# A change to a kernel

A Trainium2 kernel in raw Bass. Each change is traced through the code before it is run; then its result is given, and at the end why.

## The inputs

From the reference program:

~~~python
D_MODEL = 1024
BATCH = 1
SEQ = 512
DEPTH = 1
N_META = 16
CHUNK = 128
ROPE_BASE = 10000.0
EPS = 1e-6
MLA_HEADS = 8
MLA_Q_LORA = 384
MLA_KV_LORA = 256
MLA_NOPE = 64
MLA_ROPE = 32
MLA_V = 64
MLA_QK = MLA_NOPE + MLA_ROPE
RET_HEADS = 8
RET_DK = 64
RET_DV = 128
PEER_HEADS = 8
PEER_NKEYS = 128
PEER_EXPERTS = PEER_NKEYS * PEER_NKEYS
PEER_DQ = 128
PEER_TOPK = 16
PEER_BLOCK = 256
IN_SIZES = (MLA_Q_LORA, MLA_KV_LORA, MLA_ROPE, RET_HEADS * RET_DK, RET_HEADS * RET_DK,
            RET_HEADS * RET_DV, RET_HEADS * RET_DV, D_MODEL, D_MODEL)
IN_WIDTH = sum(IN_SIZES)
POOL_WINDOWS = (2, 4, 8, 16)
POOL_GROUPS = len(POOL_WINDOWS)
POOL_WIDTH = D_MODEL // 2
POOL_GW = POOL_WIDTH // POOL_GROUPS
N_HEADS = 16
HEAD_DIM = 64
N_KV_GROUPS = 2
HPG = N_HEADS // N_KV_GROUPS
NSA_WIDTH = N_HEADS * HEAD_DIM
KV_WIDTH = N_KV_GROUPS * HEAD_DIM
CMP_LEN = 32
CMP_STRIDE = 16
CMP_HIDDEN = 256
SEL_BLOCK = 64
N_SEL = 16
WINDOW = 512
Q_BLOCK = 64
SEL_BONUS = 1e4
NEG_INF = -1e30
def setup_inputs(seed=0):
    out = dict(first_inputs(seed))
    for name, value in second_inputs(seed + 1).items():
        if name != "x":
            out[name + "_2"] = value
    return out
def setup_inputs(seed=0):
    import zlib
    import numpy as np
    out = dict(_drawn_inputs(seed))
    spreads = {}
    factors = {'g_q_lora': 7.112,
     'g_kv_lora': 6.195,
     'g_qk_q': 7.521,
     'g_qk_k': 6.839,
     'g_ret_gn': 24.659,
     'pe_k_2': 57.013,
     'pe_v_2': 36.078,
     'g_ffn': 7.332,
     'norm_mix_2': 7.263,
     'pool_scale_2': 4.249,
     'w_ck1_2': 5.246,
     'w_ck2_2': 5.031,
     'norm_mlp_2': 3.056}
    for name, (base, spread) in spreads.items():
        noise = np.random.default_rng([zlib.crc32(name.encode()), seed]).standard_normal(out[name].shape)
        drawn = base * np.exp(spread * noise) if base else spread * noise
        out[name] = __import__('jax').numpy.asarray(drawn.astype(out[name].dtype))
    for name, factor in factors.items():
        out[name] = (out[name] * factor).astype(out[name].dtype)
    return out
~~~

## The kernel

This version passes the check below. Parts that the changes do not touch are left out, as marked.

~~~python
from contextlib import ExitStack
import numpy as np
import concourse.bass as bass
from concourse import mybir
F32 = mybir.dt.float32
U32 = mybir.dt.uint32
ALU = mybir.AluOpType
ACT = mybir.ActivationFunctionType
AX_X = mybir.AxisListType.X
P = 128
D = 1024
S = 512
NT = S // P
META = 16
L = META + S
KT = D // P
EPS = 1e-6
NEG = -1e30
LOWEST = -3.0e38
Q_LORA, KV_LORA, MH, NOPE, MROPE, MV = 384, 256, 8, 64, 32, 64
QK = NOPE + MROPE
RH, RDK, RDV = 8, 64, 128
PH, PK, TOPK = 8, 128, 16
PICKS = PH * TOPK
C_Q, C_KV, C_RQ, C_RK = 0, Q_LORA, Q_LORA + KV_LORA + MROPE, Q_LORA + KV_LORA + MROPE + RH * RDK
C_RV = C_RK + RH * RDK
# ... lines 27 to 32 stand in the diff
HPG = NH // NG
KVW = NG * HD
CMP_LEN, CMP_STRIDE, CMP_HID = 32, 16, 256
NCMP = S // CMP_STRIDE - CMP_LEN // CMP_STRIDE + 1
WINDOW, SEL_BLOCK, N_SEL = 512, 64, 16
D_FF = 4 * D
E_Q = POOL_W
E_KC = E_Q + NH * HD
E_KS = E_KC + 2 * KVW
E_GN = E_KS + 4 * KVW
E_GM = E_GN + 3 * NH
# ... lines 44 to 50 stand in the diff
PAD = 16
def constants():
    def rope(pos, half):
        inv = (10000.0 ** (-np.arange(half, dtype=np.float32) / half)).astype(np.float32)
        ang = (np.asarray(pos, np.float32)[:, None] * inv[None]).astype(np.float32)
        return np.stack([np.cos(ang), np.sin(ang)], 1).astype(np.float32)
    def tiles(a, tiles_with_meta):
        out = np.zeros((P, NT + tiles_with_meta) + a.shape[1:], np.float32)
        if tiles_with_meta:
            out[:META, 0] = a[:META]
            a = a[META:]
        out[:, tiles_with_meta:] = a.reshape((NT, P) + a.shape[1:]).swapaxes(0, 1)
        return out
    r = np.arange(P)
    gamma = 1.0 - 2.0 ** (-5.0 - np.arange(RH))
    steps = np.arange(L)[None, :] - r[:, None]
    decay = np.where(steps[:, None] >= 0, gamma[None, :, None] ** np.maximum(steps, 0)[:, None] * RDK ** -0.5, 0.0)
    t = np.arange(S)
    ends = np.arange(NCMP) * CMP_STRIDE + CMP_LEN - 1
    seen = (ends[None] <= t[:, None]).astype(np.float32)
    counts = np.stack([1.0 / np.minimum(np.arange(PAD) + 1, w) for w in WINDOWS])
    c = {
        "identity": np.eye(P),
        "rope_mla": tiles(rope(np.arange(L), MROPE // 2), 1),
        "rope_ret": tiles(rope(np.arange(L), RDK // 2), 1),
        "rope_nsa": tiles(rope(t, HD // 2), 0),
        "rope_cmp": rope(ends, HD // 2),
        "decay": decay,
        "causal": np.where(r[None, :] <= r[:, None], 0.0, NEG),
        "cmp_bias": tiles(np.where(seen > 0, 0.0, NEG), 0),
        "cmp_seen": tiles(seen, 0),
        "inv_count": np.broadcast_to(counts[None], (P,) + counts.shape),
        "iota": np.broadcast_to(np.arange(TOPK)[None], (P, TOPK)),
    }
    return {k: np.ascontiguousarray(v, dtype=np.float32) for k, v in c.items()}
class Core:
    def __init__(self, nc):
        self.nc = nc
        self.w = self.picks = self.psum = self.h = self.identity = self.gain = self.semaphore = None
class Item:
    def __init__(self, q, keys, columns, biases, blocks, seen, gates, out, add):
        self.q, self.keys, self.columns, self.biases = q, keys, columns, biases
        self.blocks, self.seen, self.gates, self.out, self.add = blocks, seen, gates, out, add
def linker(eng, sem):
    count = [0]
    def link(ins):
        count[0] += 1
        ins.then_inc(sem, 1)
        eng.wait_ge(sem, count[0])
    return link
def weight_plan(a):
    def cols(w, c0, n, kt=KT, k0=0):
        return w.rearrange("(k p) n -> p k n", p=P)[:, k0:k0 + kt, c0:c0 + n]
    plan = [("cq", cols(a["w_in"], C_Q, Q_LORA), NT), ("ckv", cols(a["w_in"], C_KV, KV_LORA + MROPE), NT + 1)]
    plan += [(("uq", b), cols(a["w_uq"], 384 * b, 384, 3), NT) for b in range(2)]
    plan += [(("ukv", b), cols(a["w_ukv"], 512 * b, 512, 2), NT + 1) for b in range(2)]
# ... lines 107 to 121 stand in the diff
        second += [(("q", b), cols(a["w_in2"], E_Q + 512 * b, 512), n) for b in range(2)]
        second += [("kcvc", a["w_kcvc"].rearrange("(k p) n -> p k n", p=P), 4), ("kv", cols(a["w_in2"], E_KS, 512), n),
                   ("gn", cols(a["w_in2"], E_GN, 3 * NH), n)]
        second += [("ck1", a["w_ck1"], 2), ("cv1", a["w_cv1"], 2)]
        for b in range(2):
            second += [(("ga", b), cols(a["w_in2"], E_GM + 512 * b, 512), 4), (("yp", b), cols(a["w_proj_pool"], 512 * b, 512, 4), 4),
                       (("gb", b), cols(a["w_in2"], E_GM + D + 512 * b, 512), 4), (("yn", b), cols(a["w_proj_nsa"], 512 * b, 512), 4)]
        second += [(("out", b), cols(a["w_out"], 512 * b, 512), n) for b in range(2)]
        second += [(("ff1", b), cols(a["w_ff1"], 512 * b, 512), 4) for b in range(D_FF // 512)]
        second += [(("ff2", b, k), cols(a["w_ff2"], 512 * b, 512, KT, KT * k), n) for b in range(2) for k in range(4)]
        plan += [((name, half), view, products) for name, view, products in second]
    return plan
class Weights:
    def __init__(self, nc, ctx, plan):
        self.nc, self.plan = nc, plan
        self.ring = ctx.enter_context(nc.sbuf_tensor("weight_ring", [P, RING, SLAB], F32))
        self.landed = [ctx.enter_context(nc.semaphore(f"slab_landed{r}")) for r in range(RING)]
        self.products_done = ctx.enter_context(nc.semaphore("products_done"))
        self.number = {name: i for i, (name, _, _) in enumerate(plan)}
        self.products = [0]
        for _, _, n in plan:
            self.products.append(self.products[-1] + n)
        self.loaded = 0
    def view(self, name):
        i = self.number[name]
        _, kt, n = self.plan[i][1].shape
        return self.ring[:, i % RING, 0:kt * n].rearrange("p (k n) -> p k n", k=kt)
    def load_through(self, sp, name):
        last = -1 if name is None else self.number[name]
        while self.loaded < min(last + 1 + RING, len(self.plan)):
            i = self.loaded
            if i >= RING:
                sp.wait_ge(self.products_done, self.products[i - RING + 1])
            sp.dma_start(self.view(self.plan[i][0]), self.plan[i][1]).then_inc(self.landed[i % RING], 16)
            self.loaded += 1
    def arrived(self, pe, name):
        i = self.number[name]
        pe.wait_ge(self.landed[i % RING], 16 * (i // RING + 1))
    def product(self, name, j):
        return self.products[self.number[name]] + j + 1
class Picks:
    def __init__(self, g, ctx, peer_u, peer_v, expert, gates, shares):
        nc, self.g = g.nc, g
        sb = lambda name, shape: ctx.enter_context(nc.sbuf_tensor(f"picks_{name}", shape, F32))
        self.expert, self.gates, self.x, self.shares = expert, gates, None, shares
        self.rows = sb("rows", [P, GATHERS, D])
        self.product = sb("product", [P, D])
        self.dots, self.active, self.weight = (sb(x, [P, PICKS]) for x in ("dots", "active", "weight"))
        self.landed = [ctx.enter_context(nc.semaphore(f"picks_landed{r}")) for r in range(GATHERS)]
        self.rows_used = ctx.enter_context(nc.semaphore("picks_rows_used"))
# ... lines 172 to 177 stand in the diff
        self.weight_ready = ctx.enter_context(nc.semaphore("picks_weight_ready"))
    def share(self, tag, turns):
        self.first, self.last = self.last, self.last + self.shares.get(tag, 0)
        self.turn, self.turns = 0, turns
# ... lines 182 to 188 stand in the diff
                pool.wait_ge(self.rows_used, n - GATHERS + 1)
            pool.indirect_dma_start(
                out=self.rows[:, n % GATHERS, :], out_offset=None, in_=table,
                in_offset=bass.IndirectOffsetOnAxis(ap=self.expert[:, t, k:k + 1], axis=0),
            ).then_inc(self.landed[n % GATHERS], 16)
            self.issued += 1
    def after(self, turn):
        return self.first + (self.last - self.first) * min(turn, self.turns) // self.turns
    def activate(self, act, turn=None):
        for t in range(NT):
            dots_end = (2 * t + 1) * PICKS
            if (turn is None and self.last == dots_end) or (
                    turn is not None and self.after(turn - 1) < dots_end <= self.after(turn)):
                act.wait_ge(self.rows_used, dots_end)
                self.g.nc.scalar.activation(self.active[:], self.dots[:], ACT.Gelu).then_inc(self.active_ready, 1)
    def make_weights(self, dve, t):
        dve.wait_ge(self.active_ready, t + 1)
        if t:
            dve.wait_ge(self.rows_used, 2 * t * PICKS)
        self.g.nc.vector.tensor_tensor(self.weight[:], self.active[:], self.gates[:, t, :],
                                       ALU.mult).then_inc(self.weight_ready, 1)
        dve.wait_ge(self.weight_ready, t + 1)
        self.weights = t + 1
    def use(self, dve):
        nc = self.g.nc
        self.turn += 1
        while self.used < self.after(self.turn):
            n = self.used
            t, table, k = self.steps[n]
            if table is not self.peer_u and self.weights == t:
                self.make_weights(dve, t)
            row = self.rows[:, n % GATHERS, :]
            dve.wait_ge(self.landed[n % GATHERS], 16 * (n // GATHERS + 1))
            if n:
                dve.wait_ge(self.rows_used, n)
            if table is self.peer_u:
                ins = nc.vector.tensor_tensor_reduce(out=self.product[:], in0=row, in1=self.x[t], scale=1.0, scalar=0.0,
                                                     op0=ALU.mult, op1=ALU.add, accum_out=self.dots[:, k:k + 1])
            else:
                h = self.g.h[:, t, :]
                ins = nc.vector.scalar_tensor_tensor(out=h, in0=row, scalar=self.weight[:, k:k + 1], in1=h, op0=ALU.mult,
                                                     op1=ALU.add)
            ins.then_inc(self.rows_used, 1)
            self.used += 1
def row_tile(t):
    return (META, slice(0, META)) if t == 0 else (P, slice(META + P * (t - 1), META + P * t))
def evacuations(owners, n):
    return owners[:n + 1].count(owners[n])
def token_major(g, name, t, xT, columns, rows):
    w = g.w.view(name)
    return (name, t, rows, w.shape[2], [(xT[:, k, columns], w[:, k, :]) for k in range(w.shape[1])])
def feature_major(g, name, j, xT, columns):
    w = g.w.view(name)
    return (name, j, P, columns.stop - columns.start,
            [(w[:, k, P * j:P * j + P], xT[:, k, columns]) for k in range(w.shape[1])])
def multiply(g, pe, products, owners, drained):
    for n, (name, j, rows, cols, pairs) in enumerate(products):
        if j == 0:
            g.w.arrived(pe, name)
        if n >= BANKS:
            pe.wait_ge(drained[owners[n - BANKS]], evacuations(owners, n - BANKS))
        for k, (lhsT, rhs) in enumerate(pairs):
            mm = g.nc.tensor.matmul(g.psum[0:rows, n % BANKS, 0:cols], lhsT, rhs, start=(k == 0),
                                    stop=(k == len(pairs) - 1))
        mm.then_inc(g.w.products_done, 1)
def product_stage(g, tag, products, outputs, last_slab, functions=None, ropes=None, loads=()):
    nc = g.nc
    functions = functions or [None] * len(products)
    owners = ["act" if functions[n] or ropes or n % 2 else "dve" for n in range(len(products))]
    with ExitStack() as ctx:
        drained = {e: g.semaphore(f"{tag}_drained_{e}") for e in ("act", "dve")}
        s_link, s_loaded = g.semaphore(f"{tag}_link"), g.semaphore(f"{tag}_loaded")
        if ropes:
            width = max(int(np.prod(src.shape[1:])) for _, (_, src, _) in ropes)
            tmp = [ctx.enter_context(nc.sbuf_tensor(f"{tag}_tmp{i}", [P, width], F32)) for i in range(2)]
# ... lines 264 to 284 left out
        def _(act):
            for n, (name, j, _, _, _) in enumerate(products):
# ... lines 287 to 292 left out
        def _(dve):
            for n, (name, j, _, _, _) in enumerate(products):
# ... lines 295 to 304 left out
def residual_stage(g, tag, names, xT, tiles, last_slab):
    nc = g.nc
    n_tiles = tiles[1] - tiles[0]
    products = [token_major(g, names[b], t, xT, slice(P * t, P * t + P), P) for b in range(2) for t in range(n_tiles)]
    with ExitStack() as ctx:
        drained = {"dve": g.semaphore(f"{tag}_drained")}
        g.picks.share(tag, len(products))
        block = ctx.enter_context(nc.Block())
        @block.gpsimd
        def _(pool):
            g.picks.issue(pool)
        @block.sync
        def _(sp):
            g.w.load_through(sp, last_slab)
        @block.tensor
        def _(pe):
            multiply(g, pe, products, ["dve"] * len(products), drained)
        @block.vector
        def _(dve):
            for n, (name, t, rows, cols, _) in enumerate(products):
                b = n // n_tiles
                h = g.h[:, tiles[0] + t, 512 * b:512 * b + 512]
                g.picks.use(dve)
                dve.wait_ge(g.w.products_done, g.w.product(name, t))
                nc.vector.tensor_tensor(h, h, g.psum[:, n % BANKS, :], ALU.add).then_inc(drained["dve"], 1)
def norm_stage(g, tag, sources, width, outT=None, gain_columns=None, token_out=None, gain_rows=None, loads=None,
# ... lines 331 to 333 left out
    with ExitStack() as ctx:
# ... lines 335 to 361 left out
        def _(act):
# ... lines 363 to 365 left out
            for t, (src, rows, _) in enumerate(sources):
# ... lines 367 to 384 left out
        def _(dve):
# ... lines 386 to 391 left out
            for t, (src, rows, _) in enumerate(sources):
# ... lines 393 to 405 left out
        if outT is not None:
            @block.tensor
            def _(pe):
                for t, (_, rows, _) in enumerate(sources):
# ... lines 410 to 416 left out
def turn_stage(g, tag, sources, rows_out, scale=1.0):
    nc = g.nc
    with ExitStack() as ctx:
# ... lines 420 to 429 left out
        def _(pe):
            for n, (blocks, rows, _) in enumerate(sources):
                if n >= BANKS:
                    pe.wait_ge(s_drained[n % 2], (n - BANKS) // 2 + 1)
                for c, src in enumerate(blocks):
# ... lines 435 to 438 left out
        def _(act):
            for n, (blocks, rows, dst) in enumerate(sources):
# ... lines 441 to 444 left out
        def _(dve):
            for n, (blocks, rows, dst) in enumerate(sources):
# ... lines 447 to 452 left out
    rows, heads, _, half = shape
# ... lines 454 to 476 left out
def mla_qk_stage(g, q, k, k_pe, q_gain, k_gain, rope_table, hnT, gateT, last_slab):
    nc = g.nc
    products = [feature_major(g, ("rg", b), j, hnT, slice(META, L)) for b in range(2) for j in range(4)]
    assert len(products) <= BANKS
    with ExitStack() as ctx:
# ... lines 482 to 504 left out
        def _(act):
            act.wait_ge(s_mean, 1)
            nc.scalar.activation(root[:], mean[:], ACT.Sqrt).then_inc(s_root, 1)
            for i, (name, j, _, _, _) in enumerate(products):
# ... lines 509 to 511 left out
        def _(dve):
            link = linker(dve, s_link)
            link(nc.vector.memset(sums[:], 1.0))
            for i, (x, roped, _, _) in enumerate(units):
# ... lines 516 to 522 left out
            for i, (x, roped, gain, t) in enumerate(units):
# ... lines 524 to 530 left out
def attention_stage(g, tag, items, head_dim, group, buffers=None):
# ... lines 532 to 535 left out
    lag, late = (2, 3) if depth == 4 else (1, 2)
# ... lines 537 to 539 left out
    with ExitStack() as ctx:
# ... lines 541 to 566 left out
        def _(pe):
            for i in range(n_items + late):
# ... lines 569 to 578 left out
                if i >= late:
                    j, it = i - late, items[i - late]
# ... lines 581 to 583 left out
                    for m, (_, keys, v) in enumerate(it.blocks):
# ... lines 585 to 587 left out
                if lag <= i < n_items + lag:
# ... lines 589 to 596 left out
                    for m, (col, keys, _) in enumerate(it.blocks):
# ... lines 598 to 600 left out
        def _(act):
            for i in range(n_items + lag):
# ... lines 603 to 609 left out
                if i >= lag:
# ... lines 611 to 615 left out
                    full = [m for m, b in enumerate(blocks) if m < 4 and b[1] == P]
                    if full:
                        ins = nc.scalar.copy(probsT[:, j % 2, 0:P * len(full)], g.psum[:, 4 + j % 2, 0:P * len(full)])
                    for m, (_, keys, _) in enumerate(blocks):
# ... lines 620 to 624 left out
        def _(dve):
            link = linker(dve, s_link)
            for i in range(n_items + late + 1):
# ... lines 628 to 638 left out
                if i >= late + 1:
                    j, it = i - late - 1, items[i - late - 1]
# ... lines 641 to 659 left out
def retention_stage(g, rqT, rkT, rv, decay, y, decayed, last_slab):
    nc = g.nc
    n_m = NT + 1
    with ExitStack() as ctx:
# ... lines 664 to 670 left out
        def _(pe):
            for h in range(RH + 1):
                if h < RH:
                    part = slice(RDK * (h % 2), RDK * (h % 2) + RDK)
# ... lines 675 to 759 left out
def merge_stage(g, tag, half, names, gate_input, gate_columns, inputs, mergedT):
    nc = g.nc
    gate_a, prod_a, gate_b, prod_b = names
    products, owners = [], []
    width = gate_columns.stop - gate_columns.start
    for b in range(2):
        for gate, prod, (x, columns) in ((gate_a, prod_a, inputs[0]), (gate_b, prod_b, inputs[1])):
            products += [feature_major(g, ((gate, b), half), j, gate_input, gate_columns) for j in range(4)]
            products += [feature_major(g, ((prod, b), half), j, x, columns) for j in range(4)]
            owners += ["act"] * 4 + ["dve"] * 4
    with ExitStack() as ctx:
# ... lines 771 to 786 left out
        def _(act):
            done = 0
            for n, (name, j, _, _, _) in enumerate(products):
# ... lines 790 to 798 left out
        def _(dve):
            done = 0
            for n, (name, j, _, _, _) in enumerate(products):
# ... lines 802 to 804 left out
                out = mergedT[:, 4 * (n // 16) + j, :]
# ... lines 806 to 814 left out
def peer_select_stage(g, tag, t, columns, pqT, keysT, iota, expert, gates):
    nc = g.nc
    with ExitStack() as ctx:
        sb = lambda name, shape, dt=F32: ctx.enter_context(nc.sbuf_tensor(f"{tag}_{name}", shape, dt))
        sem = lambda name: g.semaphore(f"{tag}_{name}")
        scratch = sb("scratch", [P, 2 * PH * PK])
        rest = scratch[:].rearrange("p (n k) -> p n k", n=2 * PH)
        best = sb("best", [P, PH, 2, TOPK])
        at = sb("at", [P, PH, 2, TOPK], U32)
        at_f = sb("at_f", [P, PH, 2, TOPK])
        cand = sb("cand", [P, PH, TOPK, TOPK])
        cand_rest = scratch[:].rearrange("p (h k) -> p h k", h=PH)
        top, pick = sb("top", [P, PH, TOPK]), sb("pick", [P, PH, TOPK], U32)
        part, part_f = sb("part", [P, 2, PH, TOPK], U32), sb("part_f", [P, 2, PH, TOPK])
        equal = scratch[:].rearrange("p (h a b) -> p h a b", h=PH, a=TOPK)
        number = sb("number", [P, 2, PH, TOPK])
        over, weight = sb("over", [P, PH, TOPK]), sb("weight", [P, PH, TOPK])
        total, inverse = sb("total", [P, PH]), sb("inverse", [P, PH])
        s_scores, s_over, s_exp, s_link = (sem(x) for x in ("scores", "over_ready", "exp", "link"))
        g.picks.share(tag, 4 * 3 * PH)
# ... lines 835 to 842 left out
        def _(pe):
            for h in range(PH):
                for half in range(2):
                    rows = slice(64 * half, 64 * half + 64)
                    mm = nc.tensor.matmul(scores(2 * h + half), pqT[rows, h, columns], keysT[rows, :],
# ... lines 848 to 854 left out
        def _(dve):
# ... lines 856 to 875 left out
            top16([(best[:, h, half, :], at[:, h, half, :], scores(2 * h + half), rest[:, 2 * h + half, :])
                   for h in range(PH) for half in range(2)])
            nc.vector.tensor_copy(at_f[:], at[:])
            link(nc.vector.tensor_tensor(cand[:], best[:, :, 0, :].unsqueeze(3).to_broadcast([P, PH, TOPK, TOPK]),
                                         best[:, :, 1, :].unsqueeze(2).to_broadcast([P, PH, TOPK, TOPK]), ALU.add))
            top16([(top[:, h, :], pick[:, h, :], cand[:, h].rearrange("p a b -> p (a b)"), cand_rest[:, h, :])
                   for h in range(PH)])
            nc.vector.tensor_tensor(over[:], top[:], top[:, :, 0:1].to_broadcast([P, PH, TOPK]),
# ... lines 884 to 887 left out
            for half in range(2):
                shape = [P, PH, TOPK, TOPK]
# ... lines 890 to 900 left out
            link(nc.vector.tensor_tensor(gates[:, t, :].rearrange("p (h k) -> p h k", h=PH), weight[:],
                                         inverse[:].unsqueeze(2).to_broadcast([P, PH, TOPK]), ALU.mult))
# ... lines 903 to 911 left out
def compress_input_stage(g, tag, h2T, half, pe_table, kc, last_slab):
    nc = g.nc
    first, last = (P * t // CMP_STRIDE for t in HALVES[half])
    name = ("kcvc", half)
    products = [feature_major(g, name, j, h2T, slice(0, CMP_STRIDE * (last - first))) for j in range(4)]
    with ExitStack() as ctx:
# ... lines 918 to 930 left out
        def _(dve):
            for j in range(4):
                dve.wait_ge(g.w.products_done, g.w.product(name, j))
                for part in range(2):
                    rows = slice(HD * part, HD * part + HD)
                    n0, n1 = max(first - part, 0), min(last - part, NCMP)
# ... lines 937 to 943 left out
def compress_stage(g, tag, half, n, kc, w2, rope_cmp, k_cmpT, v_cmp, last_slab):
    nc = g.nc
    with ExitStack() as ctx:
# ... lines 947 to 962 left out
        def _(pe):
            for x, name in enumerate((("ck1", half), ("cv1", half))):
                g.w.arrived(pe, name)
                w1 = g.w.view(name)
# ... lines 967 to 986 left out
        def _(act):
            for x, name in enumerate((("ck1", half), ("cv1", half))):
# ... lines 989 to 993 left out
        def _(dve):
# ... lines 995 to 998 left out
            view = lambda x: x[:].rearrange("p (h a b) -> p h a b", h=NG, a=2)
            rope(nc, link, view(k_roped), view(k_tok), rope_cmp, tmp)
# ... lines 1001 to 1011 left out
    width = hi - lo
# ... lines 1013 to 1058 left out
def mlp_up_stage(g, tag, half, h2T, aT, last_slab):
    nc = g.nc
    n_slabs = D_FF // 512
    width = P * (HALVES[half][1] - HALVES[half][0])
    products = [feature_major(g, (("ff1", b), half), j, h2T, slice(0, width)) for b in range(n_slabs) for j in range(4)]
    with ExitStack() as ctx:
# ... lines 1065 to 1079 left out
        def _(act):
            for n, (name, j, _, _, _) in enumerate(products):
# ... lines 1082 to 1092 left out
def mlp_down_stage(g, tag, half, aT, last_slab):
    nc = g.nc
    groups = D_FF // P // KT
    first, last = HALVES[half]
    n_tiles = last - first
    with ExitStack() as ctx:
# ... lines 1099 to 1108 left out
        def _(pe):
            for b in range(2):
                for k in range(groups):
                    name = (("ff2", b, k), half)
                    g.w.arrived(pe, name)
                    w = g.w.view(name)
# ... lines 1115 to 1137 left out
def build(nc, a):
    with ExitStack() as whole:
        g = Core(nc)
        alloc = lambda ctx, name, shape, dt=F32: ctx.enter_context(nc.sbuf_tensor(name, shape, dt))
# ... lines 1142 to 1163 left out
        expert, gates = alloc(whole, "expert", [P, NT, PICKS], U32), alloc(whole, "gates_sb", [P, NT, PICKS])
        late_x = alloc(whole, "xn_late", [P, 2, D])
        g.picks = Picks(g, whole, a["peer_u"], a["peer_v"], expert, gates, SHARES)
# ... lines 1167 to 1171 left out
        with ExitStack() as first:
            hnT = alloc(first, "hnT", [P, KT, L])
# ... lines 1174 to 1176 left out
            with ExitStack() as s:
# ... lines 1178 to 1181 left out
                norm_stage(g, "n1", sources, D, outT=hnT, gain_columns=g.gain["g_mix"], loads=loads)
            with ExitStack() as mla:
# ... lines 1184 to 1186 left out
                with ExitStack() as s:
# ... lines 1188 to 1194 left out
                    with ExitStack() as lat:
                        cq, cqT = lend(ynT, [P, NT, Q_LORA]), lend(ynT, [P, 3, S], NT * Q_LORA)
                        ckvT = lend(g.picks.rows, [P, 2, L], (2 * NT + 1) * MH * QK)
                        products = [token_major(g, "cq", t, hnT, row_tile(t + 1)[1], P) for t in range(NT)]
                        outputs = [cq[:, t, :] for t in range(NT)]
                        for t in range(NT + 1):
                            rows, columns = row_tile(t)
                            products.append(token_major(g, "ckv", t, hnT, columns, rows))
                            outputs.append(ckv[0:rows, t, :])
                        product_stage(g, "lat", products, outputs, "ckv")
                        norm_stage(g, "nq", [(cq[:, t, :], P, slice(P * t, P * t + P)) for t in range(NT)], Q_LORA,
                                   outT=cqT, gain_columns=g.gain["g_q_lora"])
                        norm_stage(g, "nkv", [(ckv[0:row_tile(t)[0], t, 0:KV_LORA],) + row_tile(t) for t in range(NT + 1)],
                                   KV_LORA, outT=ckvT, gain_columns=g.gain["g_kv_lora"])
                        products, outputs = [], []
                        for b in range(2):
                            for t in range(NT):
                                products.append(token_major(g, ("uq", b), t, cqT, slice(P * t, P * t + P), P))
                                outputs.append(q[:, t, 384 * b:384 * b + 384])
                        for b in range(2):
                            for t in range(NT + 1):
                                rows, columns = row_tile(t)
                                products.append(token_major(g, ("ukv", b), t, ckvT, columns, rows))
                                heads = slice(4 * b, 4 * b + 4)
                                keys = k_heads[0:rows, t, :].rearrange("p (h d) -> p h d", h=MH)[:, heads, 0:NOPE]
                                vals = v[0:rows, t, :].rearrange("p (h d) -> p h d", h=MH)[:, heads, :]
                                outputs.append([(keys, lambda x: x.rearrange("p (h d) -> p h d", h=4)[:, :, 0:NOPE]),
                                                (vals, lambda x: x.rearrange("p (h d) -> p h d", h=4)[:, :, NOPE:])])
                        product_stage(g, "up", products, outputs, ("ukv", 1), loads=tables)
                    mla_qk_stage(g, q, k_heads, ckv[:, :, KV_LORA:], q_gain, k_gain, table, hnT, ynT, ("rg", 1))
                    sources = []
                    for t in range(NT):
                        for h0 in (0, 4):
                            sources.append(([q[:, t, QK * h:QK * h + QK] for h in range(h0, h0 + 4)], P,
                                            qT[:, h0:h0 + 4, P * t:P * t + P]))
                    turn_stage(g, "tq", sources, QK, scale=QK ** -0.5)
                    sources = []
                    for t in range(NT + 1):
                        rows, columns = row_tile(t)
                        for h0 in (0, 4):
                            sources.append(([k_heads[0:rows, t, QK * h:QK * h + QK] for h in range(h0, h0 + 4)], rows,
                                            kT[:, h0:h0 + 4, columns]))
                    turn_stage(g, "tk", sources, QK)
                items = []
                for t in range(NT):
                    for h in range(MH):
                        lo = 512 - P * (t + 1)
                        vh = v[:, :, MV * h:MV * h + MV]
                        items.append(Item(
                            q=qT[:, h, P * t:P * t + P], columns=(lo, 512 + META),
                            keys=[(kT[:, h, META:META + P * (t + 1)], lo), (kT[:, h, 0:META], 512)],
                            biases=[(causal[:], 512 - P)], seen=None, gates=None, add=False,
                            blocks=[(lo + P * m, P, vh[:, m + 1, :]) for m in range(t + 1)] + [(512, META, vh[0:META, 0, :])],
                            out=o_tok[:, t, MV * h:MV * h + MV]))
                attention_stage(g, "ma", items, MV, 2, (lend(g.picks.rows, [P, 2, S + META]),
                                                        lend(g.picks.rows, [P, 2, 5 * P], 2 * (S + META))))
            clear_semaphores()
            with ExitStack() as ret:
                rqT, rkT = lend(late_x, [P, RH // 2, S]), alloc(ret, "rkT", [P, RH // 2, L])
                rv = alloc(ret, "rv", [P, NT + 1, RH * RDV])
                rq, rk = lend(g.picks.rows, [P, NT, RH * RDK]), lend(g.picks.rows, [P, NT + 1, RH * RDK], NT * RH * RDK)
                decay = alloc(ret, "decay_sb", [P, RH, L])
                products, outputs, ropes = [], [], []
                for name, dst, c0 in (("rq", rq, 0), ("rk", rk, 0), (("rv", 0), rv, 0), (("rv", 1), rv, 512)):
                    for t in range(NT if name == "rq" else NT + 1):
                        i = t + 1 if name == "rq" else t
                        rows, columns = row_tile(i)
                        products.append(token_major(g, name, t, hnT, columns, rows))
                        outputs.append(dst[0:rows, t, c0:c0 + 512])
                        if name in ("rq", "rk"):
                            view = dst[0:rows, t, :].rearrange("p (h a b) -> p h a b", h=RH, a=2)
                            ropes.append((len(products) - 1, (view, view, ret_table[0:rows, i, :, :])))
                product_stage(g, "rp", products, outputs, ("rv", 1), ropes=ropes, loads=[(decay[:], a["decay"])])
                sources = [([rq[:, t, P * c:P * c + P] for c in range(4)], P, rqT[:, :, P * t:P * t + P])
                           for t in range(NT)]
                for t in range(NT + 1):
                    rows, columns = row_tile(t)
                    sources.append(([rk[0:rows, t, P * c:P * c + P] for c in range(4)], rows, rkT[:, :, columns]))
                turn_stage(g, "tr", sources, P)
                y = lend(g.picks.rows, [P, RH, NT * RDV])
                retention_stage(g, rqT, rkT, rv, decay, y, lend(g.picks.rows, [P, 2, RET_WIDTH], RH * NT * RDV), ("rv", 1))
                group_norm_stage(g, y, g.gain["g_ret_gn"], ynT)
            g_ffn = alloc(first, "g_ffn_sb", [P, D])
            keysT, iota = alloc(first, "keysT_sb", [P, PK]), alloc(first, "iota_sb", [P, TOPK])
# ... lines 1279 to 1311 stand in the diff
            kT, kv = alloc(second, "nsa_kT", [HD, 4, S]), alloc(second, "nsa_kv", [P, NT, 512])
            kc = alloc(second, "kc", [P, 2, NG, S])
            k_cmpT, v_cmp = alloc(second, "k_cmpT", [HD, NG, NCMP]), alloc(second, "v_cmp", [NCMP, NG * HD])
            pe_table = alloc(second, "pe_sb", [P, 2, CMP_STRIDE])
            w_pool, w2 = alloc(second, "w_pool_sb", [P, 4, P]), alloc(second, "w2_sb", [P, 2, 2, HD])
            table = alloc(second, "rope_nsa_sb", [P, NT, 2, HD // 2])
            table_cmp = alloc(second, "rope_cmp_sb", [NCMP, 2, HD // 2])
            causal, inv_count = alloc(second, "causal2_sb", [P, P]), alloc(second, "inv_count_sb", [P, 4, PAD])
            bias, seen = alloc(second, "cmp_bias_sb", [P, NT, NCMP]), alloc(second, "cmp_seen_sb", [P, NT, NCMP])
            load_stage(g, "nsa", [(pe_table[:], a["pe_table"]), (w2[:, 0], a["w_ck2"].rearrange("(j p) d -> p j d", p=P)),
                                  (w2[:, 1], a["w_cv2"].rearrange("(j p) d -> p j d", p=P)), (table[:], a["rope_nsa"]),
                                  (table_cmp[:], a["rope_cmp"]), (w_pool[:], a["w_pool"].rearrange("g c d -> c g d")),
                                  (causal[:], a["causal"]), (inv_count[:], a["inv_count"]), (bias[:], a["cmp_bias"]), (seen[:], a["cmp_seen"])])
            assert S // SEL_BLOCK <= N_SEL and WINDOW >= S
            for half, (first_tile, last_tile) in enumerate(HALVES):
                clear_semaphores()
                tiles = range(first_tile, last_tile)
                lo, hi = P * first_tile, P * last_tile
                width = hi - lo
                local = lambda t: slice(P * (t - first_tile), P * (t - first_tile) + P)
                tag = lambda name: f"{name}_{half}"
                with ExitStack() as mixer:
                    h2T, ypT = alloc(mixer, tag("h2T"), [P, KT, width]), alloc(mixer, tag("ypT"), [P, 4, width])
                    o = alloc(mixer, tag("nsa_o"), [P, len(tiles), NH * HD])
                    norm_stage(g, tag("n2"), [(g.h[:, t, :], P, local(t)) for t in tiles], D, outT=h2T,
                               gain_columns=g.gain["norm_mix"])
                    product_stage(g, tag("u"), [feature_major(g, ("u", half), j, h2T, slice(0, width)) for j in range(4)],
                                  [uT[:, j, PAD + lo:PAD + hi] for j in range(4)], ("u", half))
                    pool_stage(g, tag("pool"), uT, (lo, hi), inv_count, w_pool, g.gain["pool_scale"], ypT)
                    with ExitStack() as nsa:
                        qT = alloc(nsa, tag("nsa_qT"), [HD, NH, width])
                        branch_gates = alloc(nsa, tag("branch_gates"), [P, len(tiles), 3 * NH])
                        with ExitStack() as s:
                            q = alloc(s, tag("nsa_q"), [P, len(tiles), NH * HD])
                            products, outputs = [], []
                            for b in range(2):
                                for t in tiles:
                                    products.append(token_major(g, (("q", b), half), t - first_tile, h2T, local(t), P))
                                    outputs.append(q[:, t - first_tile, 512 * b:512 * b + 512])
                            product_stage(g, tag("nq2"), products, outputs, (("q", 1), half))
                            compress_input_stage(g, tag("kc"), h2T, half, pe_table, kc, ("kcvc", half))
                            products, outputs = [], []
                            for t in tiles:
                                products.append(token_major(g, ("kv", half), t - first_tile, h2T, local(t), P))
                                outputs.append(kv[:, t, :])
                            for t in tiles:
                                products.append(token_major(g, ("gn", half), t - first_tile, h2T, local(t), P))
                                outputs.append(branch_gates[:, t - first_tile, :])
                            product_stage(g, tag("nkv2"), products, outputs, ("gn", half),
                                          functions=[None] * len(tiles) + [ACT.Sigmoid] * len(tiles))
                            n_blocks = (hi - CMP_LEN) // CMP_STRIDE + 1
                            compress_stage(g, tag("cmp"), half, n_blocks, kc, w2, table_cmp[0:n_blocks],
                                           k_cmpT[:, :, 0:n_blocks], v_cmp[0:n_blocks, :], ("cv1", half))
                            jobs = []
                            for t in tiles:
                                view = q[:, t - first_tile, :].rearrange("p (h a b) -> p h a b", h=NH, a=2)
                                jobs.append((view, view, table[:, t, :, :]))
                                for c0 in (0, 2 * KVW):
                                    view = kv[:, t, c0:c0 + KVW].rearrange("p (h a b) -> p h a b", h=NG, a=2)
                                    jobs.append((view, view, table[:, t, :, :]))
                            rope_stage(g, tag("nr"), jobs, NH * HD)
                            sources = []
                            for t in tiles:
                                for h0 in range(0, NH, 4):
                                    sources.append(([q[:, t - first_tile, HD * h:HD * h + HD] for h in range(h0, h0 + 4)], P,
                                                    qT[:, h0:h0 + 4, local(t)]))
                            turn_stage(g, tag("tq2"), sources, HD, scale=HD ** -0.5)
                            turn_stage(g, tag("tk2"), [([kv[:, t, c:c + HD] for c in (0, HD, 2 * KVW, 2 * KVW + HD)], P,
                                                        kT[:, :, P * t:P * t + P]) for t in tiles], HD)
                        items = []
                        for t in tiles:
                            for h in range(NH):
                                grp = h // HPG
                                common = dict(q=qT[:, h, local(t)], out=o[:, t - first_tile, HD * h:HD * h + HD])
                                gates3 = branch_gates[:, t - first_tile, 3 * h:3 * h + 3]
                                items.append(Item(
# ... lines 1388 to 1400 left out
                    turn_stage(g, tag("to2"), [([o[:, t - first_tile, P * c:P * c + P] for c in range(c0, c0 + 4)], P,
                                                oT[:, c0:c0 + 4, local(t)]) for t in tiles for c0 in (0, 4)], P)
                    mergedT = alloc(mixer, tag("mergedT2"), [P, KT, width])
                    merge_stage(g, tag("m2"), half, ("ga", "yp", "gb", "yn"), h2T, slice(0, width),
                                ((ypT, slice(0, width)), (oT, slice(0, width))), mergedT)
                    residual_stage(g, tag("out"), [(("out", 0), half), (("out", 1), half)], mergedT, (first_tile, last_tile),
# ... lines 1407 to 1450 left out
    data = arrays(inputs)
# ... lines 1452 to 1457 left out
~~~

## The check

Each version is built for the chip and then run in the instruction-level simulator with its race detector on. The run must end, and the outputs must be finite and agree with the reference within bounds. A version can fail by a data race, a semaphore race, a deadlock, NaN or inf, wrong values, a read of memory that it has not written, or a refusal by the build. The simulator fills memory that was never written with NaN and refuses most reads of bytes that still belong to an earlier tile.

## Change 1, to the kernel above

~~~diff
--- before.py
+++ after.py
@@ -27,6 +27,7 @@
 C_RG = C_RV + RH * RDV
 C_ZA = C_RG + RH * RDV
 C_ZR = C_ZA + D
+STARTS = ((0, 1), (1, NT))
 HALVES = ((0, NT // 2), (NT // 2, NT))
 POOL_W, WINDOWS = 512, (2, 4, 8, 16)
 NH, HD, NG = 16, 64, 2
@@ -44,7 +45,7 @@
 RING = 3
 SLAB = KT * 512
 BANKS = 8
-SHARES = {"sel1": 128, "to_1": 2, "m1_1": 74, "mix_1": 20, "np_1": 12, "pq_1": 20, "sel2": 128, "sel3": 128,
+SHARES = {"to_1": 2, "m1_1": 126, "mix_1": 36, "np_1": 12, "pq_1": 30, "sel1": 50, "sel2": 128, "sel3": 128,
           "n2_0": 9, "u_0": 12, "pool_0": 10, "nq2_0": 20, "kc_0": 14, "nkv2_0": 16, "cmp_0": 26, "nr_0": 12, "tq2_0": 4,
           "tk2_0": 2, "na_0": 225, "to2_0": 4, "m2_0": 50, "out_0": 16, "n3_0": 4, "ff1_0": 42, "ff2_0": 46}
 GATHERS = 8
@@ -107,15 +108,15 @@
     plan += [(("rg", b), cols(a["w_in"], C_RG + 512 * b, 512), 4) for b in range(2)]
     plan += [("rq", cols(a["w_in"], C_RQ, 512), NT), ("rk", cols(a["w_in"], C_RK, 512), NT + 1)]
     plan += [(("rv", b), cols(a["w_in"], C_RV + 512 * b, 512), NT + 1) for b in range(2)]
-    for half in range(len(HALVES)):
-        n = HALVES[half][1] - HALVES[half][0]
+    for run in range(len(STARTS)):
+        n = STARTS[run][1] - STARTS[run][0]
         late = []
         for b in range(2):
             late += [(("za", b), cols(a["w_in"], C_ZA + 512 * b, 512), 4), (("ya", b), cols(a["w_mla_out"], 512 * b, 512, 4), 4),
                      (("zr", b), cols(a["w_in"], C_ZR + 512 * b, 512), 4), (("yr", b), cols(a["w_ret_out"], 512 * b, 512), 4)]
         late += [(("mix", b), cols(a["w_mix_out"], 512 * b, 512), n) for b in range(2)]
         late += [(("pq", b), cols(a["w_peer_q"], 512 * b, 512), 4) for b in range(2)]
-        plan += [((name, half), view, products) for name, view, products in late]
+        plan += [((name, run), view, products) for name, view, products in late]
     for half in range(len(HALVES)):
         n = HALVES[half][1] - HALVES[half][0]
         second = [("u", cols(a["w_in2"], 0, 512), 4)]
@@ -172,6 +173,7 @@
         self.steps = [(t, table, k) for t in range(NT) for table in (peer_u, peer_v) for k in range(PICKS)]
         self.peer_u = peer_u
         self.issued = self.used = self.first = self.last = 0
+        self.known = 0
         self.turn = self.turns = 0
         self.weights = 0
         self.active_ready = ctx.enter_context(nc.semaphore("picks_active_ready"))
@@ -182,7 +184,7 @@
     def issue(self, pool):
         if self.last == self.first:
             return
-        while self.issued < min(self.last + GATHERS, len(self.steps)):
+        while self.issued < min(self.last + GATHERS, self.known):
             n = self.issued
             t, table, k = self.steps[n]
             if n >= GATHERS:
@@ -1279,33 +1281,34 @@
             early_x = alloc(first, "xn_early", [P, 2, D])
             g.picks.x = [early_x[:, 0, :], early_x[:, 1, :], late_x[:, 0, :], late_x[:, 1, :]]
             load_stage(g, "peer", [(g_ffn[:], a["g_ffn"].partition_broadcast(P)), (keysT[:], a["keysT"]), (iota[:], a["iota"])])
-            for half, (first_tile, last_tile) in enumerate(HALVES):
+            for run, (first_tile, last_tile) in enumerate(STARTS):
                 clear_semaphores()
                 tiles = range(first_tile, last_tile)
                 width = P * len(tiles)
                 local = lambda t: slice(P * (t - first_tile), P * (t - first_tile) + P)
-                tag = lambda name: f"{name}_{half}"
+                tag = lambda name: f"{name}_{run}"
                 whole_range = slice(P * first_tile, P * last_tile)
                 with ExitStack() as s:
                     oT, mergedT = alloc(s, tag("oT"), [P, 4, width]), alloc(s, tag("mergedT"), [P, KT, width])
                     turn_stage(g, tag("to"), [([o_tok[:, t, P * c:P * c + P] for c in range(4)], P, oT[:, :, local(t)])
                                               for t in tiles], P)
-                    merge_stage(g, tag("m1"), half, ("za", "ya", "zr", "yr"), hnT,
+                    merge_stage(g, tag("m1"), run, ("za", "ya", "zr", "yr"), hnT,
                                 slice(META + P * first_tile, META + P * last_tile),
                                 ((oT, slice(0, width)), (ynT, whole_range)), mergedT)
-                    residual_stage(g, tag("mix"), [(("mix", 0), half), (("mix", 1), half)], mergedT, (first_tile, last_tile),
-                                   (("mix", 1), half))
+                    residual_stage(g, tag("mix"), [(("mix", 0), run), (("mix", 1), run)], mergedT, (first_tile, last_tile),
+                                   (("mix", 1), run))
                 with ExitStack() as s:
                     pqT = alloc(s, tag("pqT"), [P, PH, width])
                     with ExitStack() as n:
                         xnT = alloc(n, tag("xnT"), [P, KT, width])
                         norm_stage(g, tag("np"), [(g.h[:, t, :], P, local(t)) for t in tiles], D, outT=xnT,
                                    token_out=g.picks.x[first_tile:last_tile], gain_rows=g_ffn[:])
-                        products = [feature_major(g, (("pq", b), half), j, xnT, slice(0, width)) for b in range(2) for j in range(4)]
-                        product_stage(g, tag("pq"), products, [pqT[:, h, :] for h in range(PH)], (("pq", 1), half))
+                        products = [feature_major(g, (("pq", b), run), j, xnT, slice(0, width)) for b in range(2) for j in range(4)]
+                        product_stage(g, tag("pq"), products, [pqT[:, h, :] for h in range(PH)], (("pq", 1), run))
                     for t in tiles:
                         peer_select_stage(g, f"sel{t}", t, local(t), pqT, keysT, iota[:], expert, gates)
-                        if t in (1, 2):
+                        g.picks.known = 2 * PICKS * (t + 1)
+                        if t == 2:
                             picks_weight_stage(g)
         with ExitStack() as second:
             uT = alloc(second, "uT", [P, 4, PAD + S])
~~~

### Trace

1. The hunks, in order.
- `STARTS = ((0, 1), (1, NT))`: tile runs of 1 and 3 tiles; `HALVES` stays.
- `SHARES`: m1_1 74→126, mix_1 20→36, pq_1 20→30, sel1 128→50, with to_1 and np_1 unchanged.
- `weight_plan`: the late slabs iterate over `STARTS`; the mix product count `n` becomes 1, then 3.
- `Picks.__init__` adds `known = 0`; `issue` is bounded by `known` in place of 1024.
- `build`: the loop runs over `STARTS`, so widths are 128 and 384 for oT, mergedT, pqT and xnT; tags take `run`; `known` is set after each select; the weight stage runs only at t == 2.

2. Weight plan. `residual_stage` makes `for b in range(2) for t in range(n_tiles)`, so each mix slab has 1 product in run 0 and 3 in run 1. The plan's `n = STARTS[run][1] - STARTS[run][0]` gives 1 and 3. The za, ya, zr, yr and pq slabs keep 4 products each, one per j, whatever the width. `product(name, j)` and the ring wait `self.products[i - RING + 1]` therefore agree. Names are `((x, b), run)` with run in {0, 1}, and `merge_stage` builds `((gate, b), half)` with run passed as half. The lookup closes.

3. Share totals. Run 1: to_1 2, m1_1 to 128, mix_1 to 164, np_1 to 176, pq_1 to 206, sel1 to 256. Then sel2 gives 384 and sel3 gives 512. The second part adds 9+12+10+20+14+16+26+12+4+2 = 125, so 637; na_0 gives 862, to2_0 866, m2_0 916, out_0 932, n3_0 936, ff1_0 978, ff2_0 1024. `steps` has 4·2·128 = 1024 entries, so the total agrees.

4. Are expert indices written before a gather reads them? In run 0 every share is 0, so `issue` returns. After sel0 `known` = 256, and `expert[:, 0]` was written in sel0's block.
- to_1 issues min(2+8, 256) = 10 steps; m1_1 goes to 136, mix_1 to 172, np_1 to 184, pq_1 to 214.
- sel1 goes to min(264, 256) = 256, which stops short of `expert[:, 1]`, being written in that very block. Without `known` eight gathers would read it early.
- After sel1 `known` = 512; sel2 goes to min(392, 512) = 392, all tile 1. After sel2 `known` = 768; sel3 goes to 520, whose last eight use tile 2, written in sel2.
- After sel3 `known` = 1024, so the second part is bounded as before.
Every used step is issued: sel1 uses through 255 and issues through 255. Closed.

5. Gather ring. Step n waits `rows_used >= n - 7`, and its landing wait is `16 * (n // GATHERS + 1)` on slot n % 8. For n = 135 the pool waits for 128, which the vector engine reaches on m1_1's last turn. For n = 256, slot 0, it waits for 249, met at the end of sel1. Each slot has one DMA in flight, so the full multiple of 16 means landed, as the Trainium skill's DMA page requires.

6. Do the picks touch h or x tiles in use elsewhere? Steps 0–127 read `x[0]` = `early_x[:, 0]`, written by np_0. During np_1 the outputs are `g.picks.x[1:4]`, which exclude x[0]. Steps 128–255 update `h[:, 0]` during mix_1, np_1, pq_1 and sel1; mix_1 adds into tiles 1–3 and np_1 reads tiles 1–3. Tile 0's residual finished in mix_0. Steps 256–383 read x[1], written in np_1; steps 384–511 update `h[:, 1]` in sel3. The second part's n2_0 reads tiles 0 and 1 while steps from 512 on work on tile 2's dots. Disjoint.

`late_x` and `picks.rows` were lent to retention, whose stages precede run 0. Closed.

7. Who activates tile 0's dots now? `make_weights` waits `active_ready >= 1` before step 128, the first use in mix_1. The t == 1 weight stage, which did this when last was 128, is gone. After sel1 last is 256, so it would match no dots_end anyway. The remaining source is `activate(act, turn)` inside m1_1. If `share` gets 32 turns there, after(31) = 2 + 126·31//32 = 124 and after(32) = 128, so the condition `after(turn-1) < 128 <= after(turn)` holds at turn 32 only.

The activation calls in merge are left out. The passing shares say something: 896 must be crossed in m2_0 (866 to 916), which is a merge stage, and the fourth Gelu must happen there. Hence merge does call `activate` with turns. With 32 turns 896 falls at turn 20, n = 19, an act-owned product; 128 now falls at n = 31, a dve-owned product. If the call sat behind an owner test, turn 32 would be missed and mix_1 would hang. The printed lines do not settle this. The act loop enumerates all products, which fits a call for every n.

8. Cycle check if the call runs at turn 32. ScalarE waits `rows_used >= 128`; VectorE's turn 32 uses steps 124–127, all peer_u, with no wait on `active_ready`. ScalarE has already served every gate, since the last act-owned product is n = 27. No cycle.

9. Later Gelus. sel2 ends at 384 = (2·1+1)·128, and `picks_weight_stage` at t == 2 activates tile 1. 640 lies in na_0 and 896 in m2_0, as before. Four activations give active_ready 1 to 4 for waits t+1. Overwriting dots at step 256 follows `active_ready >= 1` through step 128; overwriting active follows rows_used 384, after weight 0 was made. Closed.

10. Bank widths. Run 1's feature-major products are 384 columns, 1536 bytes, inside a 2 KiB bank; run 0's use 128. `hnT` columns run to META+512 = 528. `turn_stage` packs 4×128 columns. Norm handles 3 sources, and n1 already handled 5. Closed.

11. Space, in KiB per partition. Whole-kernel parts in sight: ring 48, rows 32, product 4, dots/active/weight 1.5, h 16, identity 0.5, expert and gates 4, late_x 8: 114. With hnT 16.5, o_tok 8, ynT 16 and ret_table 1.25: 155.75. (h, identity, o_tok, ynT and ret_table sizes follow from their uses.) Other constants are common to both sums below.
- The unchanged "rp" stage adds rkT 8.25, rv 20, decay 16.5 and two tmp of 2: 204.5, or 209408 bytes.
- sel in run 1 adds g_ffn 4, keysT 0.5, iota 0.0625, early_x 8, pqT 12, and its own 16384+6144+2048+64 = 24640 bytes: 204.375, or 209280 bytes. That is 128 bytes below a stage already accepted.
- np/pq stand at 192.3 before norm's scratch, merge at 186.3 before its gate buffers. Those allocations are left out; roughly 12 and 18 KiB remain below the same mark.

12. Semaphores. `clear_semaphores()` still opens each run; run 1 carries one select more and run 0 one less. Persistent pick semaphores stay monotonic. The waits of the removed t == 1 stage are replaced by step 7's activation.

13. Weighing. Index readiness, tile disjointness, slab counts and the select allocation close. Open are merge's activation on its last turn (a hang if missed) and norm's and merge's scratch at width 384 (a build refusal if large). The riskiest new access is the gather during sel1, closed by `min(self.last + GATHERS, self.known)`. The forecast leans to a pass, since 2 + 126 = 128 lands precisely where a merge turn can activate.

Verdict before the run: it passes the check (chance of passing: 69 in 100).

### Result

The version passed the check.

## Why change 1 passed

A near version read memory that it had not written, or went out of bounds:

~~~text
RuntimeError: Attempt to read data for sbuf tensor expert (id: 10) accessed memory that's uninitialized
~~~

From that version to this one:

~~~diff
--- before.py
+++ after.py
@@ -174,4 +174,5 @@
         self.peer_u = peer_u
         self.issued = self.used = self.first = self.last = 0
+        self.known = 0
         self.turn = self.turns = 0
         self.weights = 0
@@ -184,5 +185,5 @@
         if self.last == self.first:
             return
-        while self.issued < min(self.last + GATHERS, len(self.steps)):
+        while self.issued < min(self.last + GATHERS, self.known):
             n = self.issued
             t, table, k = self.steps[n]
@@ -1307,4 +1308,5 @@
                     for t in tiles:
                         peer_select_stage(g, f"sel{t}", t, local(t), pqT, keysT, iota[:], expert, gates)
+                        g.picks.known = 2 * PICKS * (t + 1)
                         if t == 2:
                             picks_weight_stage(g)
~~~

The riskiest place is the gather prefetch in sel1. The shares before it sum to 206, so sel1's 50 bring `self.last` to 256. The old bound, `min(self.last + GATHERS, len(self.steps))`, then lets the Pool queue issue steps 256 to 263. Those belong to t = 1 and take their row numbers from `self.expert[:, 1, k:k + 1]`, which the same sel1 stage is still computing.

The near version has that bound. Its message names `expert` as uninitialized; it does not name the step, but by the counts sel1 is the likely place, since earlier stages issue at most through step 213, all tile 0.

Here `known` is 256 after sel0 and becomes 512 only once sel1 has been emitted. `min(self.last + GATHERS, self.known)` stops sel1 at 256, and sel2 issues the eight deferred steps. No needed gather is lost: `self.last` is 256, 384 and 512 in sel1, sel2 and sel3, against `known` of 256, 512 and 768.

The old shares ended sel1 at 128, so its prefetch reached only step 135, inside tile 0. The rule comes from the code, which must write an index before a gather reads it, and from the message.

On a chip. No chip run of this version is shown, and a pass in the simulator leaves that open.

The trace in hindsight. The forecast was right. Step 4 decided it: it found the eight early gathers and the bound that holds them back, and it checked that every used step is still issued. Step 7 rested on left-out lines: it inferred from the passing shares that the merge stage calls `activate` with turns, and left open whether the last turn of m1_1 is served. The pass shows that this last turn is served. Step 11 left the norm and merge scratch open; the build accepted both at width 384.

To carry over. When the work shares of a gather ring with prefetch are moved, compare each stage's `last + GATHERS` with the index tiles finished before that stage, and check that the new bound never falls below what the stage consumes.
